# Ordering on the GpSimd queue where the weight-pair phase hands its SBUF region over to the branch-weight splits

A Trainium2 kernel in raw Bass, reviewed for correctness before it was run.

## The reference

~~~python
import jax, jax.numpy as jnp
from jax import lax
import numpy as np
D_MODEL = 1024
BATCH = 1
SEQ = 1024
DEPTH = 1
ATTN_HEADS = 16
ATTN_KV_HEADS = 4
ATTN_HEAD_DIM = 64
ATTN_GROUPS = ATTN_HEADS // ATTN_KV_HEADS
ATTN_WIDTH = ATTN_HEADS * ATTN_HEAD_DIM
ATTN_KV_WIDTH = ATTN_KV_HEADS * ATTN_HEAD_DIM
WINDOW = 128
ATTN_BLOCK = 128
MLSTM_HEADS = 8
MLSTM_QK_DIM = 64
MLSTM_V_DIM = 128
MLSTM_QK_WIDTH = MLSTM_HEADS * MLSTM_QK_DIM
MLSTM_V_WIDTH = MLSTM_HEADS * MLSTM_V_DIM
MLSTM_CHUNK = 64
CONV_WIDTH = 4
FORGET_BIAS_LO = 3.0
FORGET_BIAS_HI = 6.0
M_INIT = -1e30
RMS_EPS = 1e-6
SPLIT_SIZES = (ATTN_WIDTH, ATTN_KV_WIDTH, ATTN_KV_WIDTH, ATTN_WIDTH,
               MLSTM_QK_WIDTH, MLSTM_QK_WIDTH, MLSTM_V_WIDTH, MLSTM_HEADS, MLSTM_HEADS,
               MLSTM_V_WIDTH, MLSTM_V_WIDTH, D_MODEL, D_MODEL)
SPLIT_IDX = tuple(sum(SPLIT_SIZES[:i + 1]) for i in range(len(SPLIT_SIZES) - 1))
PROJ_WIDTH = sum(SPLIT_SIZES)
F_GATE_OFFSET = sum(SPLIT_SIZES[:8])
kernel_name = 'hybrid_swa_sink_mlstm_gated_merge'
def rms_norm(x, w):
    xf = x.astype(jnp.float32)
    y = xf * lax.rsqrt(jnp.mean(xf * xf, axis=-1, keepdims=True) + RMS_EPS)
    return (y * w.astype(jnp.float32)).astype(x.dtype)
def head_rms_norm(h, w):
    y = h * lax.rsqrt(jnp.mean(h * h, axis=-1, keepdims=True) + RMS_EPS)
    return y * w.astype(jnp.float32).reshape(MLSTM_HEADS, MLSTM_V_DIM)
def sliding_window_sink_attention(q, k, v, sinks):
    B, T = q.shape[0], q.shape[1]
    nb = T // ATTN_BLOCK
    qb = q.reshape(B, nb, ATTN_BLOCK, ATTN_KV_HEADS, ATTN_GROUPS, ATTN_HEAD_DIM)
    kb = k.reshape(B, nb, ATTN_BLOCK, ATTN_KV_HEADS, ATTN_HEAD_DIM)
    vb = v.reshape(B, nb, ATTN_BLOCK, ATTN_KV_HEADS, ATTN_HEAD_DIM)
    def with_prev(t):
        prev = jnp.concatenate([jnp.zeros_like(t[:, :1]), t[:, :-1]], axis=1)
        return jnp.concatenate([prev, t], axis=2)
    kw, vw = with_prev(kb), with_prev(vb)
    scores = jnp.einsum('bnqkgd,bnskd->bnkgqs', qb, kw).astype(jnp.float32) * (ATTN_HEAD_DIM ** -0.5)
    blk = jnp.arange(nb)[:, None] * ATTN_BLOCK
    q_pos = blk + jnp.arange(ATTN_BLOCK)[None, :]
    k_pos = blk - ATTN_BLOCK + jnp.arange(2 * ATTN_BLOCK)[None, :]
    rel = q_pos[:, :, None] - k_pos[:, None, :]
    allowed = (rel >= 0) & (rel < WINDOW) & (k_pos[:, None, :] >= 0)
    scores = jnp.where(allowed[None, :, None, None], scores, -jnp.inf)
    sink = sinks.astype(jnp.float32).reshape(ATTN_KV_HEADS, ATTN_GROUPS)[None, None, :, :, None, None]
    sink = jnp.broadcast_to(sink, scores.shape[:-1] + (1,))
    probs = jax.nn.softmax(jnp.concatenate([scores, sink], axis=-1), axis=-1)[..., :-1]
    out = jnp.einsum('bnkgqs,bnskd->bnqkgd', probs.astype(v.dtype), vw)
    return out.reshape(B, T, ATTN_WIDTH)
def causal_depthwise_conv(u, w, b):
    out = lax.conv_general_dilated(u, w[:, None, :], window_strides=(1,),
                                   padding=[(CONV_WIDTH - 1, 0)],
                                   dimension_numbers=('NWC', 'WIO', 'NWC'),
                                   feature_group_count=u.shape[-1])
    return out + b
def mlstm_chunkwise(q, k, v, i_pre, f_pre):
    B, T, H, dk = q.shape
    dv = v.shape[-1]
    nc = T // MLSTM_CHUNK
    def chunked(t):
        return jnp.moveaxis(t.reshape((B, nc, MLSTM_CHUNK) + t.shape[2:]), 3, 1)
    q = chunked(q) * (dk ** -0.5)
    k = chunked(k)
    v = chunked(v)
    ig = chunked(i_pre)
    logf = jax.nn.log_sigmoid(chunked(f_pre))
    b = jnp.cumsum(logf, axis=-1)
    causal = jnp.tril(jnp.ones((MLSTM_CHUNK, MLSTM_CHUNK), dtype=bool))
    log_d = jnp.where(causal, b[..., :, None] - b[..., None, :] + ig[..., None, :], -jnp.inf)
    g = b[..., -1]
    a = g[..., None] - b + ig
    m_loc = jnp.max(a, axis=-1)
    wts = jnp.exp(a - m_loc[..., None])
    c_loc = jnp.einsum('bhcl,bhclv,bhclk->bhcvk', wts, v, k)
    n_loc = jnp.einsum('bhcl,bhclk->bhck', wts, k)
    def step(carry, inp):
        c, n, m = carry
        g_c, m_l, c_l, n_l = inp
        m_new = jnp.maximum(g_c + m, m_l)
        s_prev = jnp.exp(g_c + m - m_new)
        s_loc = jnp.exp(m_l - m_new)
        c_new = s_prev[..., None, None] * c + s_loc[..., None, None] * c_l
        n_new = s_prev[..., None] * n + s_loc[..., None] * n_l
        return (c_new, n_new, m_new), (c, n, m)
    init = (jnp.zeros((B, H, dv, dk), q.dtype), jnp.zeros((B, H, dk), q.dtype),
            jnp.full((B, H), M_INIT, q.dtype))
    xs = (jnp.moveaxis(g, 2, 0), jnp.moveaxis(m_loc, 2, 0),
          jnp.moveaxis(c_loc, 2, 0), jnp.moveaxis(n_loc, 2, 0))
    _, (c_prev, n_prev, m_prev) = lax.scan(step, init, xs)
    c_prev = jnp.moveaxis(c_prev, 0, 2)
    n_prev = jnp.moveaxis(n_prev, 0, 2)
    m_prev = jnp.moveaxis(m_prev, 0, 2)
    m_inter = b + m_prev[..., None]
    m_row = jnp.maximum(m_inter, jnp.max(log_d, axis=-1))
    s = jnp.einsum('bhclk,bhcsk->bhcls', q, k) * jnp.exp(log_d - m_row[..., None])
    inter = jnp.exp(m_inter - m_row)
    num = jnp.einsum('bhcls,bhcsv->bhclv', s, v) + inter[..., None] * jnp.einsum('bhcvk,bhclk->bhclv', c_prev, q)
    den = jnp.sum(s, axis=-1) + inter * jnp.einsum('bhck,bhclk->bhcl', n_prev, q)
    h = num / jnp.maximum(jnp.abs(den), jnp.exp(-m_row))[..., None]
    return jnp.moveaxis(h, 1, 3).reshape(B, T, H, dv)
def hybrid_layer(x, norm_w, w_in, b_in, attn_sinks, conv_w, conv_b, mlstm_norm_w,
                 w_branch_attn, w_branch_mlstm, w_out):
    B, T, _ = x.shape
    f32 = jnp.float32
    h = rms_norm(x, norm_w)
    proj = jnp.einsum('btd,de->bte', h, w_in) + b_in
    (a_q, a_k, a_v, a_z, m_q, m_k, m_v, m_i, m_f, m_o, m_z,
     g_attn, g_mlstm) = jnp.split(proj, SPLIT_IDX, axis=-1)
    attn = sliding_window_sink_attention(a_q.reshape(B, T, ATTN_HEADS, ATTN_HEAD_DIM),
                                         a_k.reshape(B, T, ATTN_KV_HEADS, ATTN_HEAD_DIM),
                                         a_v.reshape(B, T, ATTN_KV_HEADS, ATTN_HEAD_DIM),
                                         attn_sinks)
    branch_a = jnp.einsum('bte,ed->btd', attn * jax.nn.silu(a_z), w_branch_attn)
    qk = jax.nn.silu(causal_depthwise_conv(jnp.concatenate([m_q, m_k], axis=-1), conv_w, conv_b))
    mq, mk = jnp.split(qk, 2, axis=-1)
    h_tilde = mlstm_chunkwise(mq.reshape(B, T, MLSTM_HEADS, MLSTM_QK_DIM).astype(f32),
                              mk.reshape(B, T, MLSTM_HEADS, MLSTM_QK_DIM).astype(f32),
                              m_v.reshape(B, T, MLSTM_HEADS, MLSTM_V_DIM).astype(f32),
                              m_i.astype(f32), m_f.astype(f32))
    h_m = head_rms_norm(h_tilde, mlstm_norm_w).reshape(B, T, MLSTM_V_WIDTH).astype(x.dtype)
    h_m = jax.nn.sigmoid(m_o) * h_m * jax.nn.silu(m_z)
    branch_m = jnp.einsum('bte,ed->btd', h_m, w_branch_mlstm)
    merged = jax.nn.sigmoid(g_attn) * branch_a + jax.nn.sigmoid(g_mlstm) * branch_m
    return x + jnp.einsum('btd,de->bte', merged, w_out)
def setup_inputs(seed: int = 0) -> dict:
    key = jax.random.key(seed)
    ks = jax.random.split(key, 12)
    nrm = jax.random.normal
    x = nrm(ks[0], (BATCH, SEQ, D_MODEL), jnp.float32)
    norm_w = 1.0 + 0.02 * nrm(ks[1], (DEPTH, D_MODEL), jnp.float32)
    w_in = nrm(ks[2], (DEPTH, D_MODEL, PROJ_WIDTH), jnp.float32) * (D_MODEL ** -0.5)
    b_in = 0.01 * nrm(ks[3], (DEPTH, PROJ_WIDTH), jnp.float32)
    b_in = b_in.at[:, F_GATE_OFFSET:F_GATE_OFFSET + MLSTM_HEADS].add(
        jnp.linspace(FORGET_BIAS_LO, FORGET_BIAS_HI, MLSTM_HEADS, dtype=jnp.float32))
    attn_sinks = 0.5 * nrm(ks[4], (DEPTH, ATTN_HEADS), jnp.float32)
    conv_w = nrm(ks[5], (DEPTH, CONV_WIDTH, 2 * MLSTM_QK_WIDTH), jnp.float32) * (CONV_WIDTH ** -0.5)
    conv_b = 0.01 * nrm(ks[6], (DEPTH, 2 * MLSTM_QK_WIDTH), jnp.float32)
    mlstm_norm_w = 1.0 + 0.02 * nrm(ks[7], (DEPTH, MLSTM_V_WIDTH), jnp.float32)
    w_branch_attn = nrm(ks[8], (DEPTH, ATTN_WIDTH, D_MODEL), jnp.float32) * (ATTN_WIDTH ** -0.5)
    w_branch_mlstm = nrm(ks[9], (DEPTH, MLSTM_V_WIDTH, D_MODEL), jnp.float32) * (MLSTM_V_WIDTH ** -0.5)
    w_out = nrm(ks[10], (DEPTH, D_MODEL, D_MODEL), jnp.float32) * (D_MODEL ** -0.5)
    final_norm_w = 1.0 + 0.02 * nrm(ks[11], (D_MODEL,), jnp.float32)
    return {'x': x, 'norm_w': norm_w, 'w_in': w_in, 'b_in': b_in, 'attn_sinks': attn_sinks,
            'conv_w': conv_w, 'conv_b': conv_b, 'mlstm_norm_w': mlstm_norm_w,
            'w_branch_attn': w_branch_attn, 'w_branch_mlstm': w_branch_mlstm,
            'w_out': w_out, 'final_norm_w': final_norm_w}
def reference(x, norm_w, w_in, b_in, attn_sinks, conv_w, conv_b, mlstm_norm_w,
              w_branch_attn, w_branch_mlstm, w_out, final_norm_w):
    for layer in range(DEPTH):
        x = hybrid_layer(x, norm_w[layer], w_in[layer], b_in[layer], attn_sinks[layer],
                         conv_w[layer], conv_b[layer], mlstm_norm_w[layer],
                         w_branch_attn[layer], w_branch_mlstm[layer], w_out[layer])
    return rms_norm(x, final_norm_w)
_drawn_inputs = setup_inputs
def setup_inputs(seed=0):
    import zlib
    import numpy as np
    out = dict(_drawn_inputs(seed))
    spreads = {}
    factors = {'norm_w': 6.757,
     'attn_sinks': 200.0,
     'conv_b': 64.0,
     'mlstm_norm_w': 110.849,
     'final_norm_w': 22.621}
    for name, (base, spread) in spreads.items():
        noise = np.random.default_rng([zlib.crc32(name.encode()), seed]).standard_normal(out[name].shape)
        drawn = base * np.exp(spread * noise) if base else spread * noise
        out[name] = __import__('jax').numpy.asarray(drawn.astype(out[name].dtype))
    for name, factor in factors.items():
        out[name] = (out[name] * factor).astype(out[name].dtype)
    return out
~~~

## The kernel before

This version failed with a data race:

~~~text
RaceCondition: Single-core race (core 0)
WRITE(w_hi1_91) without proper synchronization with prior op READ(t1_75) which is Pool instruction #401, but this WRITE is only synchronized with Pool instructions through #399.
Prior Instruction I-1029 :  PL TensorTensor wait:S[w5_hi]>=32 out=[dt.float32r@ring1_lo_87_set:[[512, 128], [1, 512]]] in=[dt.float32@t1_75_set:[[512, 128], [1, 512]], dt.float32@ring1_hi_86_set:[[512, 128], [1, 512]]] op=AluOpType.subtract  update:S[w5_ready]++1
Current Instruction I-1032 :  PL TensorTensor wait:S[w_landed1]>=64 out=[dt.float32r@w_hi1_91_set:[[1024, 128], [1, 1024]]] in=[dt.float32@w_raw1_89_set:[[1024, 128], [1, 1024]], dt.float32@zero_col_153_set:[[1, 128], [0, 1024]]] op=AluOpType.add 
~~~

Parts that the change does not touch are left out, as marked.

~~~python
import concourse.bass as bass
from concourse import mybir
from contextlib import ExitStack
F32 = mybir.dt.float32
F32R = mybir.dt.float32r
BF16 = mybir.dt.bfloat16
I8 = mybir.dt.int8
ALU = mybir.AluOpType
ACT = mybir.ActivationFunctionType
AXX = mybir.AxisListType.X
ds = bass.ds
P = 128
D = 1024
T = 1024
KT = D // P
NB = T // P
HEADS, KV, HD = 16, 4, 64
GR = HEADS // KV
MH, MK, MV = 8, 64, 128
PAIRS = MH // 2
EPS = 1e-6
NEG = -1e30
BANK = 512
KB = 1024
Q0, K0, V0, Z0 = 0, 1024, 1280, 1536
MQ0, MK0, MV0, MI0, MF0, MO0, MZ0, GA0, GM0 = 2560, 3072, 3584, 4608, 4616, 4624, 5648, 6672, 7696
R_Q, R_K, R_V, R_Z, R_MQ, R_MK, R_MV, R_O, R_MZ, R_GA, R_GM = 0, 8, 10, 12, 20, 24, 28, 36, 44, 52, 60
R_NORM, R_MNORM, R_CONVW, R_CONVB, ROWS = 68, 76, 84, 116, 124
STD_TILES, BA, BM, BO = 5, 5, 13, 21
GATES = 1
TERMS = 3
MMS = 2 * KT * TERMS
KH = KT // 2
PRODUCT = KH * TERMS
PAIR = 7 * PRODUCT
WPAIRS = 32
BANK_A, BANK_B, BANK_C, BANK_D = 2, 3, 0, 1
EARLY = 3
LEAD, TAIL = 12, 12
# ... lines 40 to 63 left out
def build(nc, x, norm_w, w_in, b_in, sinks, conv_w, conv_b, mnorm_w, wba, wbm, w_out, fnorm_w, out):
    ctx = ExitStack()
    with ctx:
        def sem(name):
            return ctx.enter_context(nc.semaphore(name))
        BASE = 16512
        H_AT = BASE
        W_AT = H_AT + 112 * KB
        EV_AT = W_AT + 34 * KB
        M_AT = EV_AT + 8 * KB
# ... lines 74 to 89 left out
        H = [[h11, h12], [h21, h22]]
# ... lines 91 to 93 left out
        UA = at("u_a", H_AT, [P, 4, 2, 2, T], F32R)
        UM = at("u_m", H_AT + 64 * KB, [P, 3, 2, 2, T], F32R)
# ... lines 96 to 188 left out
        ps = ctx.enter_context(nc.psum_tensor("ps", [P, 8, BANK], F32))
        BANKS = [[0, 2, 4, 5, 6, 7, 1, 3], [4, 5, 1, 3, 6, 7, 4, 5]]
        FRESH = 6
        X = [4, 5, 6, 7]
        def dense_ps(t):
            return ps[:, 2 * slot(t):2 * slot(t) + 2, :].rearrange("p b n -> p (b n)")
        scr_k = nc.dram_tensor("k_scratch", [KV, HD, T], F32).ap()
        scr_v = nc.dram_tensor("v_scratch", [KV, P, NB, HD], F32).ap()
        scr_c = nc.dram_tensor("c_scratch", [2, MH, T], F32).ap()
        scr_u = nc.dram_tensor("u_scratch", [KT, P, T], F32).ap()
        scr_m = nc.dram_tensor("m_scratch", [KT, P, T], F32).ap()
        scr_a = nc.dram_tensor("ga_scratch", [KT, P, T], F32).ap()
        scr_g = nc.dram_tensor("gm_scratch", [KT, P, T], F32).ap()
# ... lines 202 to 428 left out
                if final(g, KV):
                    pair_weights(i + 2, MQ0, MK0)
                else:
                    pair_weights(i + 2, Q0 + 2 * P + 2 * P * g, Q0 + 3 * P + 2 * P * g)
            ended(sp, KV, attention_weights)
            def mlstm_weights(p):
                i = 13 + 5 * p
                pair_weights(i, MV0 + 2 * P * p, MV0 + P + 2 * P * p)
                pair_weights(i + 1, MO0 + 2 * P * p, MO0 + P + 2 * P * p)
                pair_weights(i + 2, MZ0 + 2 * P * p, MZ0 + P + 2 * P * p)
                pair_weights(i + 3, GM0 + 2 * P * p, GM0 + P + 2 * P * p)
                if not final(p, PAIRS):
                    pair_weights(i + 4, MQ0 + P + P * p, MK0 + P + P * p)
            ended(sp, PAIRS, mlstm_weights)
            def u_block(n, src, block, landed):
                sp.dma_start(block, src[2 * n:2 * n + 2].rearrange("a p n -> p a n")).then_inc(landed, 16)
            sp.wait_ge(u_out, 16 * KV)
            sp.wait_ge(u_half_out, 16 * KV)
            sp.wait_ge(p1_done, WPAIRS)
            u_block(0, scr_u, UA_f[:, 0, 1], ua_in[0])
            sp.wait_ge(w3_ready, WPAIRS)
            for t in (BA, BA + 1):
                sp.dma_start(w_raw[slot(t)][:], wba_cols[:, :, (t - BA) * P:(t - BA + 1) * P]).then_inc(w_in_sem[slot(t)], 16)
            sp.wait_ge(p6_done, WPAIRS)
            u_block(1, scr_u, UA_f[:, 1, 1], ua_in[1])
            sp.wait_ge(p2_done, WPAIRS)
            u_block(2, scr_u, UA_f[:, 2, 1], ua_in[2])
            sp.wait_ge(p5_done, WPAIRS)
            u_block(3, scr_u, UA_f[:, 3, 1], ua_in[3])
            sp.wait_ge(mu_out, 16 * (PAIRS - 1))
            sp.wait_ge(p7_done, WPAIRS)
            u_block(0, scr_m, UM_f[:, 0, 1], um_in)
            sp.wait_ge(p4_done, WPAIRS)
            u_block(1, scr_m, UM_f[:, 1, 1], um_in)
            sp.wait_ge(p3_done, WPAIRS)
            u_block(2, scr_m, UM_f[:, 2, 1], um_in)
            def weights(t0, tiles):
                cols = [c if isinstance(c, int) else sp.snap(c) for _, _, c in tiles]
                need = [n if isinstance(n, int) else sp.snap(n) for n in (t0 + j - 1 for j, _, _ in tiles)]
                for (j, src, _), c, n in zip(tiles, cols, need):
                    sp.wait_ge(w_split, n)
                    sp.sem_inc(sp_passed, 1)
                    s = slot(BA + j)
                    sp.dma_start(w_raw[s][:], src[:, :, ds(c, P)]).then_inc(w_in_sem[s], 16)
            weights(BA + 2, [(0, wba_cols, 2 * P), (1, wba_cols, 3 * P)])
            with sp.Fori(2, KT // 2) as i:
                weights(BA + 2 * i, [(0, wba_cols, 2 * P * i), (1, wba_cols, P + 2 * P * i)])
            def branch_m_step(i):
                weights(BM + 2 * i, [(0, wbm_cols, 2 * P * i), (1, wbm_cols, P + 2 * P * i)])
                if not later(i):
                    sp.wait_ge(tile_done, BM)
                b = i if isinstance(i, int) else sp.snap(i)
                rows = [2 * i + j if isinstance(i, int) else sp.snap(2 * i + j) for j in range(2)]
                for j in range(2):
                    sp.dma_start(UA_f[:, ds(b, 1), 1, j, :].rearrange("p a n -> p (a n)"),
                                 wo_rows[:, ds(rows[j], 1), :].rearrange("p a n -> p (a n)")).then_inc(wo_in[j], 16)
            looped(sp, KT // 2, branch_m_step)
            sp.wait_ge(w_split, BO)
            sp.dma_start(fnw, fnorm_w.partition_broadcast(P)).then_inc(fn_in, 16)
            sp.wait_ge(merged_rest, 1)
            for j in range(2):
                sp.dma_start(x_more[:, j, :], x_rows[:, j, :]).then_inc(x_again[j], 16)
            def out_step(i):
                last = isinstance(i, int) and i == NB // 2 - 1
                value = lambda v: v if isinstance(v, int) else sp.snap(v)
                done = [value(2 * i + j + 1) for j in range(2)]
                summed = [value(4 * i + 2 * j + 2) for j in range(2)]
                rows = [value(2 * i + j) for j in range(2)]
                ahead = [value(2 * i + j + 2) for j in range(2)]
                if not last:
                    for j in range(2):
                        sp.wait_ge(res_ready, summed[j])
                        sp.dma_start(x_more[:, j, :], x_rows[:, ds(ahead[j], 1), :].rearrange("p a n -> p (a n)"))\
                            .then_inc(x_again[j], 16)
                for j in range(2):
                    sp.wait_ge(y_ready, done[j])
                    part = slice(0, BANK) if last and j == 1 else slice(0, D)
                    sp.dma_start(out_rows[:, ds(rows[j], 1), part].rearrange("p a n -> p (a n)"), ev[:, j, part])\
                        .then_inc(y_out[j], 16)
                if last:
                    sp.wait_ge(y_ready, NB + 1)
                    sp.dma_start(out_rows[:, NB - 1, BANK:D], ev[:, 1, BANK:D]).then_inc(y_out[1], 16)
            out_step(0)
            with sp.Fori(1, NB // 2 - 1) as i:
                out_step(i)
            out_step(NB // 2 - 1)
            for s in range(2):
                sp.wait_ge(y_out[s], 16 * (NB // 2 + s))
                sp.wait_ge(k_out[s], 16)
            sp.wait_ge(v_out, 16 * 4)
            sp.wait_ge(ga_out, 16 * KV)
            sp.wait_ge(gm_out, 16 * PAIRS)
        @block.gpsimd
        def _(pool):
            gate_raw = w_raw[GATES][:, :, 0:P // 2]
            nc.gpsimd.memset(sumsq[:], 0.0)
            nc.gpsimd.memset(gate_raw, 0.0).then_inc(gate_slot_clear, 1)
            def triangle(dst, inside, outside, base, free_step, chan):
                nc.gpsimd.memset(dst, inside)
                pool.drain()
                nc.gpsimd.affine_select(out=dst, in_=dst, compare_op=ALU.is_ge, fill=outside, base=base,
                                        pattern=[[free_step, P]], channel_multiplier=chan)
            nc.gpsimd.memset(ident[:], 0.0)
            nc.gpsimd.memset(zero_col[:], 0.0)
            nc.gpsimd.memset(neg_col[:], NEG)
            pool.drain()
            nc.gpsimd.affine_select(out=ident[:], in_=ident[:], compare_op=ALU.not_equal, fill=1.0, base=0,
                                    pattern=[[-1, P]], channel_multiplier=1)
            triangle(from_prev[:], 1.0, 0.0, -1, 1, -1)
            triangle(cur_T[:], 1.0, 0.0, 0, 1, -1)
            triangle(prev_T[:], 1.0, 0.0, -1, -1, 1)
            triangle(causal[:], 0.0, NEG, 0, 1, -1)
            nc.gpsimd.tensor_copy(ident_b[:], ident[:])
            nc.gpsimd.memset(ones8[:], 1.0)
            nc.gpsimd.memset(sel_col[:], 0.0)
            nc.gpsimd.memset(parity_sel[:], 0.0)
            nc.gpsimd.memset(pair_mask[:], 1.0)
            pool.drain()
            for part in range(2):
                for half in range(2):
                    nc.gpsimd.affine_select(out=sel_col[:, half, :], in_=sel_col[:, half, :], compare_op=ALU.not_equal,
                                            fill=1.0, base=-32 * (2 * part + half), pattern=[[-1, PAIRS]],
                                            channel_multiplier=1)
                pool.drain()
            for q in range(PAIRS):
                v = parity_sel[:].rearrange("h (r m) -> h r m", r=2)
                nc.gpsimd.affine_select(out=v, in_=v, compare_op=ALU.not_equal, fill=1.0, base=-2 * q,
                                        pattern=[[-1, 2], [0, MK]], channel_multiplier=1)
                pool.drain()
            nc.gpsimd.affine_select(out=pair_mask[:], in_=pair_mask[:], compare_op=ALU.is_ge, fill=0.0, base=0,
                                    pattern=[[-2, PAIRS], [0, NB]], channel_multiplier=1)
            pool.drain()
            nc.gpsimd.affine_select(out=pair_mask[:], in_=pair_mask[:], compare_op=ALU.is_ge, fill=0.0, base=1,
                                    pattern=[[2, PAIRS], [0, NB]], channel_multiplier=-1).then_inc(consts_made, 1)
            def split(src, hi, lo):
                nc.gpsimd.tensor_tensor(hi, src, zero_col[:].to_broadcast(list(src.shape)), ALU.add)
                pool.drain()
                nc.gpsimd.tensor_tensor(lo, src, hi.bitcast(F32), ALU.subtract).then_inc(w_split, 1)
            def landed(t):
                return 16 * (t // 2 + 1) + (16 if t >= GATES and slot(t) == slot(GATES) else 0)
            def flat(a):
                return a.rearrange("p k n -> p (k n)")
            def split_tile(t, s):
                pool.wait_ge(w_in_sem[slot(t)], landed(t))
                split(flat(w_raw[slot(t)][:]), flat(w_hi[s][:]), flat(w_lo[s][:]))
            def add(dst, a, b, op=ALU.add):
                return nc.gpsimd.tensor_tensor(flat(dst), flat(a), flat(b), op)
            def low(raw_or_sum, ring_slot):
                hi, lo = ring_slot
                return nc.gpsimd.tensor_tensor(flat(lo[:]), flat(raw_or_sum[:]), flat(hi[:]).bitcast(F32), ALU.subtract)
            split_tile(0, 0)
            pool.wait_ge(w_in_sem[GATES], landed(GATES))
            split(gate_raw, w_hi[GATES][:, :, 0:P // 2], w_hi[GATES][:, :, P // 2:P])
            split_tile(2, 2)
            pool.wait_ge(hT_lo_ready, KT)
            f11 = s2_f[:]
            add(f11, h11[0][:].bitcast(F32), h11[1][:].bitcast(F32))
            pool.wait_ge(x_turned, 2 * KT)
            add(s4_sum[:], h12[0][:].bitcast(F32), h12[1][:].bitcast(F32))
            pool.wait_ge(tile_done, 2)
            split_tile(3, 1)
            pool.wait_ge(s1_made, 1)
            f21 = s3_f[:]
            add(f21, f11, f21, ALU.subtract).then_inc(s324_made, 1)
            pool.drain()
            add(f11, s1_f[:], f11, ALU.subtract).then_inc(s324_made, 1)
            split_tile(4, 0)
            add(s4_sum[:], s4_sum[:], f11, ALU.subtract).then_inc(s324_made, 1)
            def sums(i):
                pool.drain()
                pool.wait_ge(w11_in, 16 * i + 16)
                pool.wait_ge(w12_in, 16 * i + 16)
                add(t1[:], w12[:], w11[:], ALU.subtract).then_inc(sum_made, 1)
                pool.drain()
                pool.wait_ge(w22_in, 16 * i + 16)
                add(t2[:], w22[:], t1[:], ALU.subtract).then_inc(sum_made, 1)
                add(w12[:], w22[:], w12[:], ALU.subtract).then_inc(sum_made, 1)
                pool.drain()
                pool.wait_ge(w21_in, 16 * i + 16)
                add(t4[:], w21[:], t2[:], ALU.subtract).then_inc(sum_made, 1)
            pool.wait_ge(tile_done, 4)
            sums(0)
            def weights_of_pair(i):
                pool.wait_ge(w1_hi, i + 1)
                low(w11, ring0).then_inc(w1_ready, 1)
                pool.wait_ge(w6_hi, i + 1)
                low(t2, ring1).then_inc(w6_ready, 1)
                pool.wait_ge(w2_hi, i + 1)
                low(w21, ring2).then_inc(w2_ready, 1)
                pool.wait_ge(w7_hi, i + 1)
                low(w12, ring3).then_inc(w7_ready, 1)
                pool.wait_ge(w3_hi, i + 1)
                low(w22, ring4).then_inc(w3_ready, 1)
                pool.wait_ge(w4_hi, i + 1)
                low(t4, ring0).then_inc(w4_ready, 1)
                pool.wait_ge(w5_hi, i + 1)
                low(t1, ring1).then_inc(w5_ready, 1)
                if not final(i, WPAIRS):
                    sums(i + 1)
            ended(pool, WPAIRS, weights_of_pair)
            pool.wait_ge(p2_done, WPAIRS)
            split_tile(BA, slot(BA))
            pool.wait_ge(p3_done, WPAIRS)
            split_tile(BA + 1, slot(BA + 1))
            def split_tiles(i):
                for j in range(2):
                    s, t = slot(BA + j), BA + 2 * i + j
                    pool.wait_ge(w_in_sem[s], landed(BA + j) + 16 * i)
                    pool.wait_ge(tile_done, t - 1)
                    split(flat(w_raw[s][:]), flat(w_hi[s][:]), flat(w_lo[s][:]))
            with pool.Fori(1, KT) as i:
                split_tiles(i)
        @block.tensor
        def _(pe):
            W_SLOT = (0, 1, 2, 1, 0)
            def dense(t, s, lo, hi, gate=None, halves=False):
                for m in range(lo, hi):
                    b, r = divmod(m, KT * TERMS)
                    k, term = divmod(r, TERMS)
                    if m == 0:
                        until(pe, w_split, t + 1)
                        until(pe, tile_out, t - 1)
                    if gate is not None and term == 0 and (b == 0 or halves):
                        pe.wait_ge(gate, KT * b + k + 1)
                    w = (w_hi, w_hi, w_lo)[term][W_SLOT[t]]
                    h = H[b][k // KH][(0, 1, 0)[term]]
                    mm = nc.tensor.matmul(ps[:, 2 * s + b, :], w[:, k, :], h[:, k % KH, :],
                                          start=(r == 0), stop=(r == KT * TERMS - 1))
                if hi == MMS:
                    mm.then_inc(tile_done, 1)
            pe.wait_ge(consts_made, 1)
            pe.wait_ge(params_in, 16 * 6)
            nc.tensor.transpose(ps[:, X[3], 0:ROWS], param_rows[0:ROWS, :], ident[0:ROWS, 0:ROWS]).then_inc(params_T, 1)
            def turn(t, k):
                banks = BANKS[t // 4]
                mm = nc.tensor.transpose(ps[:, banks[k], (t % 4) * P:(t % 4 + 1) * P],
                                         xs[:, t, k * P:(k + 1) * P], ident[:])
                if t % 4 == 3:
                    mm.then_inc(x_turned, 1)
            def turn_tile(t, features):
                pe.wait_ge(x_norm, t + 1)
                table = BANKS[0].index(X[3])
                for k in [k for k in range(features) if t or k != table]:
                    turn(t, k)
                if t == 0:
                    pe.wait_ge(params_ready, 1)
                    turn(t, table)
            for t in range(4):
                turn_tile(t, KT)
            def gate_tile(b, lo, hi):
                if b == 0 and lo == 0:
                    pe.wait_ge(w_split, GATES + 1)
                for m in range(lo, hi):
                    k = m // 2
                    mm = nc.tensor.matmul(ps[:, 2 * slot(GATES) + b, :], w_hi[GATES][:, k, :],
                                          H[b][k // KH][m % 2][:, k % KH, :],
                                          start=(m == 0), stop=(m == 2 * KT - 1))
                if b == 1 and hi == 2 * KT:
                    mm.then_inc(tile_done, 1)
            dense(0, 0, 0, MMS // 2, gate=hT_lo_ready)
            gate_tile(0, 0, 6)
            pe.wait_ge(hT_lo_ready, KT)
            turn_tile(4, FRESH)
            turn_tile(5, FRESH)
            gate_tile(0, 6, 10)
            turn_tile(6, FRESH)
            turn_tile(7, FRESH)
            gate_tile(0, 10, 2 * KT)
            for k in range(FRESH, KT):
                pe.wait_ge(hT_lo_ready, KT + BANKS[1].index(BANKS[1][k]) + 1)
                for t in range(4, NB):
                    turn(t, k)
            pe.wait_ge(hT_lo_ready, KT + BANKS[1].index(1) + 1)
            dense(0, 0, MMS // 2, MMS, gate=hT_lo_ready, halves=True)
            gate_tile(1, 0, 2 * KT)
            for t in range(2, STD_TILES):
                dense(t, slot(t), 0, MMS)
            def turn_gates():
                pe.wait_ge(g_exp, 1)
                pe.wait_ge(v_ready, 2)
                for c in range(NB):
                    nc.tensor.transpose(ps[:, X[c // 4], (c % 4) * P:(c % 4 + 1) * P],
                                        g_t4[:, c * P:(c + 1) * P], ident[:])
                nc.tensor.matmul(ps[:, X[2], 0:PAIRS * NB], parity_sel[:],
                                 decay_rows[:].rearrange("h a b -> h (a b)"), start=True, stop=True)\
                    .then_inc(g_turned, 1)
            def turn_attention_v(n):
                pe.wait_ge(tile_out, 4 + n)
                for c in range(NB):
                    mm = nc.tensor.transpose(ps[:, X[2 * n + c // 4], (c % 4) * P:(c % 4 + 1) * P],
                                             ev[:, n, c * P:(c + 1) * P], ident[:])
                mm.then_inc(v_turned, 1)
            turn_attention_v(0)
            def terms(bank, weights, tokens, lo, hi):
                for m in range(lo, hi):
                    k, term = divmod(m, TERMS)
                    w = weights[(0, 0, 1)[term]]
                    h = tokens[(0, 1, 0)[term]]
                    mm = nc.tensor.matmul(ps[:, bank, :], w[:, k, :], h[:, k, :], start=(m == 0), stop=(m == PRODUCT - 1))
                return mm
            def product_1(i, lo, hi):
                if lo == 0:
                    pe.wait_ge(w1_ready, i + 1)
                    until(pe, c21_out, i)
                mm = terms(BANK_A, ring0, h11, lo, hi)
                if hi == PRODUCT:
                    mm.then_inc(p1_done, 1)
            def product_6(i, lo, hi):
                if lo == 0:
                    pe.wait_ge(w6_ready, i + 1)
                    until(pe, c22_out, i)
                mm = terms(BANK_B, ring1, s2, lo, hi)
                if hi == PRODUCT:
                    mm.then_inc(p6_done, 1)
            def product_2(i, lo, hi):
                if lo == 0:
                    pe.wait_ge(w2_ready, i + 1)
                    until(pe, c12_out, i)
                mm = terms(BANK_C, ring2, h12, lo, hi)
                if hi == PRODUCT:
                    mm.then_inc(p2_done, 1)
            def product_7(i, lo, hi):
                if lo == 0:
                    pe.wait_ge(w7_ready, i + 1)
                    until(pe, c_out, i)
                mm = terms(BANK_D, ring3, s3, lo, hi)
                if hi == PRODUCT:
                    mm.then_inc(p7_done, 1)
            def product_4(i, lo, hi):
                if lo == 0:
                    pe.wait_ge(w4_ready, i + 1)
                    pe.wait_ge(a_copied, i + 1)
                mm = terms(BANK_A, ring0, h22, lo, hi)
                if hi == PRODUCT:
                    mm.then_inc(p4_done, 1)
            def product_5(i, lo, hi):
                if lo == 0:
                    pe.wait_ge(w5_ready, i + 1)
                    pe.wait_ge(b_out, i + 1)
                mm = terms(BANK_B, ring1, s1, lo, hi)
                if hi == PRODUCT:
                    mm.then_inc(p5_done, 1)
            def product_3(i, lo, hi):
                if lo == 0:
                    pe.wait_ge(w3_ready, i + 1)
                    pe.wait_ge(c11_out, i + 1)
                mm = terms(BANK_C, ring4, s4, lo, hi)
                if hi == PRODUCT:
                    mm.then_inc(p3_done, 1)
            ORDER = (product_1, product_6, product_2, product_7, product_4, product_5, product_3)
            def pairs(i0, lo, hi):
                for q in range(lo // PRODUCT, (hi + PRODUCT - 1) // PRODUCT):
                    a, b = max(lo - q * PRODUCT, 0), min(hi - q * PRODUCT, PRODUCT)
                    if a < b:
                        ORDER[q % 7](i0 + q // 7, a, b)
            pairs(0, 0, PRODUCT)
            pe.wait_ge(s_ready, 3)
            pairs(0, PRODUCT, 2 * PRODUCT)
            turn_attention_v(1)
            pairs(0, 2 * PRODUCT, 4 * PRODUCT)
            turn_gates()
            pairs(0, 4 * PRODUCT, 6 * PRODUCT)
            pe.wait_ge(s_ready, 4)
            pairs(0, 6 * PRODUCT, PAIR)
            def scores(n):
                first = max(n - 1, 0)
                for j in range(2):
                    for r in range(2):
                        rows = slice(64 * r, 64 * r + 64)
                        o = ps[:, X[r], j * 2 * P + (P if n == 0 else 0):(j + 1) * 2 * P]
                        mm = nc.tensor.matmul(o, q_T[rows, j, n * P:(n + 1) * P], k_now[rows, first * P:(n + 1) * P],
                                              start=True, stop=True)
                return mm
            def attention_step(g):
                i0 = 1 + 3 * g
                done = [0]
                def more(hi):
                    pairs(i0, done[0], hi)
                    done[0] = hi
                for n in range(NB + 2):
                    more(attention_at(n, 0))
                    if n < NB:
                        if n == 0:
                            pe.wait_ge(k_in, 32 * (g + 1))
                            pe.wait_ge(c11_out, i0)
                            pe.wait_ge(c12_out, i0)
                            if not later(g):
                                pe.wait_ge(g_ready, 1)
                        else:
                            pe.wait_ge(cur_copied, NB * g + n)
                            pe.wait_ge(max_ready, NB * g + n)
                        scores(n).then_inc(scores_done, 1)
                    if n <= NB:
                        more(attention_at(n, 1))
                    if n >= 2:
                        m = n - 2
                        pe.wait_ge(pT_ready, NB * g + m + 1)
                        if m == 0:
                            pe.wait_ge(v_in, 16 * (g + 1))
                        if m == 0 and later(g):
                            pe.wait_ge(attn_gated, (NB - EARLY) * g)
# ... lines 830 to 965 left out
        def _(act):
            A = nc.scalar.activation
# ... lines 968 to 1383 left out
        def _(dve):
            V = nc.vector
# ... lines 1386 to 1858 left out
def kernel(x, norm_w, w_in, b_in, attn_sinks, conv_w, conv_b, mlstm_norm_w, w_branch_attn, w_branch_mlstm,
# ... lines 1860 to 1869 left out
    for name, a in ins.items():
        a = np.ascontiguousarray(a)
        arrays[f"in_{name}"] = a
        args.append(nc.dram_tensor(f"in_{name}", a.shape, mybir.dt.from_np(a.dtype), kind="ExternalInput").ap())
    args.append(nc.dram_tensor("out", (T, D), F32, kind="ExternalOutput").ap())
# ... lines 1875 to 1878 left out
~~~

## The change

The seven-product projection phase and the later branch projections share one SBUF region for their weight tiles. On its last trip GpSimd produces the low parts of the final weight pair, and then starts splitting the first branch tiles into high and low parts in the same bytes. The change drains the GpSimd queue between the two phases, so the first split starts only after every earlier GpSimd read and write of the region has finished. The existing waits on the TensorE product counters stay in place for the matmul operands.

~~~diff
--- before.py
+++ after.py
@@ -625,8 +625,9 @@
                 low(t1, ring1).then_inc(w5_ready, 1)
                 if not final(i, WPAIRS):
                     sums(i + 1)
             ended(pool, WPAIRS, weights_of_pair)
+            pool.drain()
             pool.wait_ge(p2_done, WPAIRS)
             split_tile(BA, slot(BA))
             pool.wait_ge(p3_done, WPAIRS)
             split_tile(BA + 1, slot(BA + 1))
~~~

## The check

The check is the build for the chip, then a run in the instruction-level simulator with its race detector on. The run must end, and the outputs must be finite and agree with the reference within bounds. The ways it can end:

A. it passes
B. a data race: two accesses to the same memory (SBUF, PSUM or DRAM) that nothing orders, a PSUM bank conflict among them
C. a semaphore race: a wait that different increments can meet, or an increment or clear that is not ordered with a wait and can change what the wait sees
D. deadlock or hang: instructions wait on each other for ever, whether the build finds the cycle, the simulator stops, or the run times out
E. NaN or inf turns up in an output or on the way
F. wrong values: finite, but they differ from the reference by more than the check allows
G. a read of memory that was never written or still holds another tile's data, or an access out of bounds
H. the build refuses the kernel: no space, an operand or instruction that the hardware rules do not allow, or a check of the builder such as low-precision accumulation
I. the chip stops the program with an error

## The review, before the run

**The reported pair.** The reader is `low(t1, ring1).then_inc(w5_ready, 1)` on the last trip, Pool #401. The writer is the first half of `split_tile(BA, slot(BA))`, which writes `w_hi1` over `t1`.
- The writer waits on `p2_done` and on `w_landed1 >= 64`. The landing DMA follows `sp.wait_ge(w3_ready, WPAIRS)`, and `low(w22, ring4)` is two `low` calls before #401. That matches "through #399".
- On trips 0 to 30, `sums(i + 1)` opens with `pool.drain()` before rewriting `t1`. The last trip skips `sums`, so it had no drain.
- The new drain stands after `ended(...)`, outside any loop, and covers #400 and #401. Drain followed by a wait is the form `sums` already uses, and earlier trips ran clean with it.

**Other GpSimd accesses to the region.** The low-part writes to the rings, the `w12` rewrite and the reads of `t2` and `t4` all precede the drain.

**Makers of the high parts.** They read `t1`, `t2`, `t4` and `w11` to `w22` and write the ring highs. GpSimd waited on all seven `w*_hi` semaphores at 32 before its `low` calls, so these accesses are ordered.

**TensorE reads.** This place deserves the least trust, because the addresses are not shown. `p2_done >= 32` covers only products 1, 6 and 2 of the last pair. Products 7, 4, 5 and 3 may still read ring3, ring0, ring1 and ring4.
- The sizes constrain the layout. Three temporaries plus four raw halves at 2 KB, and five rings at 4 KB, fill the 34 KB.
- `sums(0)` writes `t1`, `t2` and `t4` after `tile_done >= 4`, while tile 4 may still use `w_hi[0]` and `w_lo[0]`. The temporaries should therefore lie outside slot 0.
- Slot 1 over temporaries plus ring2 fits the choice of `p2_done`. Slot 0 waits for `p3_done`, the last product in `ORDER`, which covers every ring.
- If `w_hi1` or `w_lo1` touched ring0, ring1, ring3 or ring4, a race would remain. The visible waits do not suggest that.

**Raw tiles.** The DMAs into both `w_raw` slots follow `w3_ready` at 32, after the last GpSimd read of `w22` and, in queue order, of `w11`, `w21` and `w12`. Those raw inputs had landed before `sums` used them.

**Counts.**
- `landed(5)` = 48 + 16 = 64, which matches two increments for the gate tile, then tiles 3 and 5. `landed(6)` = 64, for tiles 0, 2, 4 and 6.
- `w_split` stands at 5 after the standard tiles, and 16 branch tiles bring it to 21, the `BO` that SP awaits.
- SP refills a raw slot for tile t after `w_split >= t - 1`, when tile t-2 has been split.
- Tile 7 waits for `tile_done >= 6`, so tile 5 is finished. That also orders GpSimd against its own earlier split, provided the hidden branch matmuls wait on `w_split` as `dense` does.

**Liveness.** The drain waits only for GpSimd instructions that already have their inputs. It adds no cross-engine edge, so it creates no cycle.

**SP activation loads.** Each `u_block` follows a `p*_done` wait for its operand slot (64 KB for UA, 48 KB for UM). `um_in` is shared by three DMAs and is safe only if its consumer waits for 48. That code is hidden. The four `ua_in` semaphores are separate.

**Shapes, dtypes, numerics, build.** The change touches none of them. Float32r outputs and the `bitcast(F32)` subtraction are as before. Everything later than the old stopping point is unproved by that run: branch matmuls, merge and final norm. Their visible semaphore arithmetic is consistent.

The drain closes the named hazard completely. The residual risk is another overlay conflict just after the handover, or a fault in the hidden tail.

A 0.64, B 0.20, C 0.03, D 0.03, E 0.01, F 0.05, G 0.02, H 0.01, I 0.01

Forecast: A.

## The result

The version failed with a semaphore race.

~~~text
SemaphoreRace: SP (I-760) increments semaphore 234:wo_in0 from 16 to 32 and is not ordered after Activation (I-7087)'s wait for it >= 16, which can be met by SP (I-721) (incremented it to 16) and also by this update: on hardware the wait may pass after either.
~~~

## The repair

A later version passed the same check. Against the failing version:

~~~diff
--- before.py
+++ after.py
@@ -473,19 +473,23 @@
             weights(BA + 2, [(0, wba_cols, 2 * P), (1, wba_cols, 3 * P)])
             with sp.Fori(2, KT // 2) as i:
                 weights(BA + 2 * i, [(0, wba_cols, 2 * P * i), (1, wba_cols, P + 2 * P * i)])
             def branch_m_step(i):
                 weights(BM + 2 * i, [(0, wbm_cols, 2 * P * i), (1, wbm_cols, P + 2 * P * i)])
                 if not later(i):
                     sp.wait_ge(tile_done, BM)
                 b = i if isinstance(i, int) else sp.snap(i)
                 rows = [2 * i + j if isinstance(i, int) else sp.snap(2 * i + j) for j in range(2)]
+                split = [2 * i + j - 1 if isinstance(i, int) else sp.snap(2 * i + j - 1) for j in range(2)]
                 for j in range(2):
+                    if later(i):
+                        sp.wait_ge(wo_hi_ready, split[j])
+                        sp.sem_inc(sp_passed, 1)
                     sp.dma_start(UA_f[:, ds(b, 1), 1, j, :].rearrange("p a n -> p (a n)"),
                                  wo_rows[:, ds(rows[j], 1), :].rearrange("p a n -> p (a n)")).then_inc(wo_in[j], 16)
             looped(sp, KT // 2, branch_m_step)
             sp.wait_ge(w_split, BO)
             sp.dma_start(fnw, fnorm_w.partition_broadcast(P)).then_inc(fn_in, 16)
             sp.wait_ge(merged_rest, 1)
             for j in range(2):
                 sp.dma_start(x_more[:, j, :], x_rows[:, j, :]).then_inc(x_again[j], 16)
             def out_step(i):
~~~

## Why

The fault is in `branch_m_step`, which the change does not touch. For each `j`, every trip issues a DMA into `UA_f[:, ds(b, 1), 1, j, :]` ending in `.then_inc(wo_in[j], 16)`. `looped(sp, KT // 2, branch_m_step)` makes four trips, so `wo_in[0]` climbs 16, 32, 48, 64. Activation waits for `>= 16` before it uses the first block. Nothing makes SP hold back the second increment until that wait has passed.

The counts show it. Here `BM` is 13, and `weights` waits for `w_split >= t0 + j - 1`.

1. On trip 0, SP waits for `w_split` at 12 and 13, starts the loads of tiles 13 and 14, waits for `tile_done >= 13`, and starts the first two `wo` DMAs.
2. On trip 1, SP waits for `w_split` at 14 and 15, starts the loads of tiles 15 and 16, skips the `tile_done` wait, and starts the next two `wo` DMAs.

`w_split >= 15` means that GpSimd has split tile 14. For that it needs the tile 14 load, which was started before the first `wo` DMA. It also needs `pool.wait_ge(tile_done, t - 1)`, which is 13 and was already met when that DMA started. Neither depends on the `wo` data or on Activation's wait. SP can therefore issue the second `wo_in[0]` DMA while the first is still in flight.

That is the message: I-721 raises the semaphore to 16, I-760 raises it to 32, and I-7087's wait for 16 can be met by either. From the order of the code, I-721 is the trip 0 DMA for `j = 0` and I-760 the trip 1 DMA. The same gap exists on trip 1 for `j = 1`. Later trips have no wait on the `wo` consumer in the printed SP code either, but their `w_split` waits need higher `tile_done` counts, and what those depend on is in lines left out. The tool names only the first pair.

The drain has nothing to do with this semaphore. The data race reported before did not come back in this run, nor in the version that passed. The run simply got further and met a fault already present in unchanged code.

In the repair, the curing line is `sp.wait_ge(wo_hi_ready, split[j])`, under `if later(i)`. Its value is `2 * i + j - 1`, so trip 1 waits for 1 and 2, and trip 3 for 5 and 6. If `wo_hi_ready` rises once per row of `w_out`, in row order, this means that row `2 * i + j - 2`, the previous one counted on `wo_in[j]`, has had its high part made. The maker must already have passed its `wo_in[j]` wait. Each later increment is then ordered after the wait on the earlier one, and at most one DMA per `wo_in` semaphore is in flight. This is a real ordering, not a way to silence the check.

The line `split = [...]` only computes the threshold. The role of `sp.sem_inc(sp_passed, 1)` is not settled: `weights` pairs it with its `w_split` wait in the same way. No run shown here tried the wait without it. The code that raises `wo_hi_ready` is left out too. The repair adds neither its declaration nor its producer, so both were already there.

## On a chip

Yes, it could: the Trainium skill's page "DMA: Bandwidth & Descriptors" says that up to 16 engines each add their own share, and that with two DMAs in flight on one semaphore a wait can pass before the first has fully landed, as was observed on trn2. Activation could then read bytes of the first `w_out` block that have not arrived, which gives wrong values without an error. How often the second DMA would start early enough is not shown.

## The review in hindsight

The review traced the handover carefully, and its finding on the drain stands: the old race did not return. It rightly called everything later than the old stopping point unproved, but missed the fault in the next sentence: "Their visible semaphore arithmetic is consistent." It had checked `w_in_sem`, `w_split` and `tile_done`, and mentioned `um_in` and `ua_in`, but never `wo_in`. It did not ask whether each increment of `wo_in` was ordered after the wait for the one before.

The printed SP code was enough to raise the suspicion. `branch_m_step` increments `wo_in[j]` by 16 on each of four trips, and its only waits are on `w_split` and, on the first trip, `tile_done`. Both neighbouring patterns wait for progress elsewhere before reloading: `weights` on `w_split`, raised by the engine that waits on `w_in_sem`, and `out_step` on `res_ready`, whose producer is in lines left out. Working trip 1 out gives `w_split >= 15`, which needs nothing later than `tile_done` at 13, a value reached before the first `wo` DMA started. The review used this same `t - 1` arithmetic for the raw slots and did not carry it to `wo_in`. It gave C 0.03.

## What to carry to other kernels

When a DMA in a loop increments the same semaphore on every trip and a consumer waits for a count below the total, find the wait that holds the next DMA back until the previous one has landed, for example until the consumer has passed its wait for it. Fresh destination bytes and matching totals do not supply it, because the semaphore is what is reused. When a change clears an early failure, check the code after the old stopping point in this way too, since the run that stopped there cannot vouch for it.
